# A change to a kernel

A Trainium2 kernel in Tile for eight cores. Each change is traced through the code before it is run; then its result is given, and at the end why.

## The inputs

From the reference program:

~~~python
D_MODEL = 1024
BATCH = 1
SEQ = 1024
DEPTH = 1
D_MIX = D_MODEL
HEAD_DIM = 64
ATTN_WIDTH = D_MIX // 2
CONV_WIDTH = D_MIX - ATTN_WIDTH
N_HEADS = ATTN_WIDTH // HEAD_DIM
N_KV_HEADS = 2
GQA_GROUP = N_HEADS // N_KV_HEADS
KV_WIDTH = N_KV_HEADS * HEAD_DIM
N_CONV_GROUPS = CONV_WIDTH // HEAD_DIM
WINDOW = 128
CONV_K = 3
IN_WIDTH = ATTN_WIDTH + 2 * KV_WIDTH + 3 * CONV_WIDTH
N_KEYS = 128
N_EXPERTS = N_KEYS * N_KEYS
PEER_HEADS = 8
PEER_TOPK = 16
D_KEY = 256
D_HALF = D_KEY // 2
PEER_CHUNK = 128
EPS = 1e-6
NEG = -1e30
kernel_name = "hybrid_swa_sink_shortconv_peer_adaln"
_drawn_inputs = setup_float32
def setup_float32(seed: int = 0) -> dict:
    key = jax.random.key(0)
    ks = jax.random.split(key, 20)
    D = D_MODEL
    f32 = jnp.float32
    return {
        "x": jax.random.normal(ks[0], (BATCH, SEQ, D), f32),
        "c": jax.random.normal(ks[1], (BATCH, D), f32),
        "w_ada": jax.random.normal(ks[2], (D, 6 * D), f32) * D ** -0.5,
        "b_ada": jax.random.normal(ks[3], (6 * D,), f32) * 0.02,
        "norm1_g": 1.0 + 0.02 * jax.random.normal(ks[4], (D,), f32),
        "w_in": jax.random.normal(ks[5], (D, IN_WIDTH), f32) * D ** -0.5,
        "b_in": jax.random.normal(ks[6], (IN_WIDTH,), f32) * 0.02,
        "attn_sinks": jax.random.normal(ks[7], (N_HEADS,), f32) * 0.5,
        "conv_w": jax.random.normal(ks[8], (CONV_K, CONV_WIDTH), f32) * CONV_K ** -0.5,
        "attn_out_g": 1.0 + 0.02 * jax.random.normal(ks[9], (ATTN_WIDTH,), f32),
        "conv_out_g": 1.0 + 0.02 * jax.random.normal(ks[10], (CONV_WIDTH,), f32),
        "w_out": jax.random.normal(ks[11], (D_MIX, D), f32) * D_MIX ** -0.5,
        "b_out": jax.random.normal(ks[12], (D,), f32) * 0.02,
        "norm2_g": 1.0 + 0.02 * jax.random.normal(ks[13], (D,), f32),
        "w_query": jax.random.normal(ks[14], (D, PEER_HEADS * D_KEY), f32) * D ** -0.5,
        "peer_keys1": jax.random.normal(ks[15], (PEER_HEADS, N_KEYS, D_HALF), f32) * D_HALF ** -0.5,
        "peer_keys2": jax.random.normal(ks[16], (PEER_HEADS, N_KEYS, D_HALF), f32) * D_HALF ** -0.5,
        "peer_u": jax.random.normal(ks[17], (N_EXPERTS, D), f32) * D ** -0.5,
        "peer_v": jax.random.normal(ks[18], (N_EXPERTS, D), f32) * PEER_HEADS ** -0.5,
        "final_g": 1.0 + 0.02 * jax.random.normal(ks[19], (D,), f32),
    }
def setup_float32(seed=0):
    import zlib
    import numpy as np
    out = dict(_drawn_inputs(seed))
    spreads = {}
    factors = {'norm1_g': 2.99,
     'b_in': 2.671,
     'attn_sinks': 173.701,
     'attn_out_g': 14.636,
     'conv_out_g': 14.258,
     'b_out': 10.459,
     'norm2_g': 10.682,
     'final_g': 21.519}
    for name, (base, spread) in spreads.items():
        noise = np.random.default_rng([zlib.crc32(name.encode()), seed]).standard_normal(out[name].shape)
        drawn = base * np.exp(spread * noise) if base else spread * noise
        out[name] = __import__('jax').numpy.asarray(drawn.astype(out[name].dtype))
    for name, factor in factors.items():
        out[name] = (out[name] * factor).astype(out[name].dtype)
    return out
def setup_inputs():
    return {k: jnp.asarray(v).astype(jnp.bfloat16) for k, v in setup_float32(0).items()}
~~~

## The kernel

This version passes the check below. Parts that the changes do not touch are left out, as marked.

~~~python
from concourse import mybir
import concourse.bass as bass
BF = mybir.dt.bfloat16
F16 = mybir.dt.float16
F32 = mybir.dt.float32
I32 = mybir.dt.int32
ALU = mybir.AluOpType
ACT = mybir.ActivationFunctionType
AX = mybir.AxisListType
C8 = ("core_a", "core_b", "hbm")
RG = [list(range(8))]
BIG = 1e30
EPS = 1e-6
def input_shard_spec():
    return {
        "w_ada": (None, C8),
        "b_ada": (C8,),
        "w_query": (None, C8),
        "peer_keys1": (C8, None, None),
        "peer_keys2": (C8, None, None),
        "peer_u": (C8, None),
        "peer_v": (C8, None),
    }
class DmaPacer:
    def __init__(self, tc, limit):
        self.tc, self.limit, self.past, self.acked = tc, limit, [], -1
# ... lines 27 to 40 left out
    def after(self, d, other):
        self.tc.add_manual_dep(
            d.ins,
            other.ins.name,
            mybir.DependencyInfo(mybir.DependencyClass.Sync, mybir.DependencyReason.DATA),
            reason="pace",
        )
def kernel(tc, ins, outs):
    nc = tc.nc
    out = outs[0]
    x = ins["x"]
    v, s, g, pe = nc.vector, nc.scalar, nc.gpsimd, nc.tensor
    with (
        tc.sbuf_pool(name="const", bufs=1) as cp,
        tc.sbuf_pool(name="big", bufs=1) as bp_,
        tc.psum_pool(name="ps", bufs=4) as pp,
        tc.tile_pool(name="dram", bufs=1, space=bass.MemoryType.DRAM) as dp,
        tc.manual_schedule(engines={mybir.EngineType.PE, mybir.EngineType.Activation, mybir.EngineType.DVE, mybir.EngineType.Pool, mybir.EngineType.SP}),
    ):
        def pbig(shape, dt=F32):
            return pp.tile(shape, dt, name="pbig", tag="pbig", bufs=4)
        K = 1024
        OFF = dict(
            win=0, xo=36 * K, xp=38 * K, xn=40 * K, hT=44 * K, dgw=161 * K, hall=0, wrecv=16 * K, ya=0,
            wada=48 * K, wout=60 * K, cg=113 * K, z=119 * K, ysq=121 * K, yg=123 * K, junk=76 * K, vt=48 * K,
            wq=149 * K, gt=81 * K, prin=149 * K, recv=95 * K, recv7=111 * K, iota16=89 * K, iota128=85 * K, a1=93 * K, a2=101 * K,
            ug=113 * K,
            unat=81 * K, keysn=153 * K, lsend=154 * K, lrecv=155 * K, wsend=149 * K,
            x1T=161 * K, h2T=165 * K, keyT=167 * K, fg=171 * K + 512, x1r=167 * K + 512,
            xT=109 * K, xb=173 * K, x1=173 * K, dg=177 * K, pr=177 * K, pT=181 * K, qT=185 * K, kT=186 * K, vv=164 * K, mixT=187 * K,
            osq=189 * K, on=191 * K, yc=192 * K, yr=125 * K, x1q=177 * K, xr=179 * K, x1g=183 * K, mg=187 * K,
            qr=36 * K, pk=38 * K, pk2=42 * K, oh0=181 * K, oh1=177 * K,
            t16_0=185 * K, t16_1=185 * K + 512, vl0=186 * K, vl1=186 * K + 512, ii0=187 * K, ii1=187 * K + 512,
            ib0=188 * K, ib1=188 * K + 256, cand=188 * K + 512, cand2=190 * K + 128, t16c=191 * K + 768,
            lists=192 * K + 256, pa0=193 * K, pa1=193 * K + 512, pb0=194 * K, pb1=194 * K + 256, gv=194 * K + 512, lT=161 * K, ltok=156 * K,
            y=181 * K, fjunk=185 * K, yo=187 * K,
        )
        class BP:
            def tile(self, shape, dt, name, bufs=1):
                return bp_.tile(shape, dt, name=name, tag=name, bufs=bufs, offset=OFF[name])
        bp = BP()
        def psm(shape, dt=F32):
            return pp.tile(shape, dt, name="psm", tag="psm", bufs=4)
        def pbig(shape, dt=F32):
            return pp.tile(shape, dt, name="pbig", tag="pbig", bufs=4)
        jmp = cp.tile([128, 128], F32, name="jmp")
        g.iota(jmp[:], pattern=[[1, 128]], base=0, channel_multiplier=-1, allow_small_or_imprecise_dtypes=True)
        epst = cp.tile([128, 1], F32, name="epst")
        g.memset(epst[:], EPS)
        ftab = cp.tile([128, 8], F32, name="ftab")
        g.memset(ftab[:], 0.0)
        g.memset(ftab[:, 0:1], 1.0)
        ada = cp.tile([128, 8, 6], F32, name="ada")
        ada_cc = tc.collective(replica_groups=RG, shared_outs=[ada[:]], sems=1)
        cc_ = ada_cc.__enter__()
        rows0 = cp.tile([14, 128], BF, name="rows0")
        s.dma_start(out=rows0[0:8, :], in_=ins["c"][0, :].rearrange("(k p) -> k p", p=128))
        s.dma_start(out=rows0[8:14, :], in_=ins["b_ada"][:].rearrange("(k p) -> k p", p=128))
        s.preload_act_table_set("natural_log_exp_and_others")
        pace = DmaPacer(tc, 1400 * 1024)
        wada = bp.tile([128, 8, 768], BF, name="wada")
        w_ada_v = ins["w_ada"].rearrange("(k p) n -> p k n", p=128)
        for q in range(4):
            pace(nc.sync, wada[:, 2 * q : 2 * q + 2, :], w_ada_v[:, 2 * q : 2 * q + 2, :])
        pid = nc.sync.partition_id()
        xo = bp.tile([128, 1024], BF, name="xo")
        xp = bp.tile([128, 1024], BF, name="xp")
        nc.sync.dma_start(out=xo[:], in_=x[0, bass.ds(pid * 128, 128), :])
        pace(nc.sync, xp[:], x[0, bass.ds(((pid + 7) % 8) * 128, 128), :])
        flag = cp.tile([128, 1], F32, name="flag")
        nc.sync.dma_start(out=flag[:], in_=ftab[:, bass.ds(pid, 1)])
        rows = cp.tile([62, 128], BF, name="rows")
        def vrow(r0, n, src):
            g.dma_start(out=rows[r0 : r0 + n, :], in_=src)
# ... lines 115 to 124 left out
        win = bp.tile([128, 8, 2304], BF, name="win")
        w_in_v = ins["w_in"].rearrange("(k p) n -> p k n", p=128)
        for q in range(2):
            pace(nc.sync, win[:, 2 * q : 2 * q + 2, 0:512], w_in_v[:, 2 * q : 2 * q + 2, 0:512])
        bv = cp.tile([128, 128], BF, name="bv")
        nc.sync.dma_start(out=bv[:], in_=b_in[640:768].partition_broadcast(128))
        sinks = cp.tile([128, 8], BF, name="sinks")
        nc.sync.dma_start(out=sinks[:], in_=ins["attn_sinks"][:].partition_broadcast(128))
        idb = cp.tile([128, 128], BF, name="idb")
        idh = cp.tile([128, 128], F16, name="idh")
        idf = cp.tile([128, 128], F32, name="idf")
        for t_ in (idb, idh, idf):
            v.tensor_scalar(out=t_[:], in0=jmp[:], scalar1=0.0, scalar2=None, op0=ALU.is_equal)
        onesb = cp.tile([128, 128], BF, name="onesb")
        v.memset(onesb[:], 1.0)
        halfs = cp.tile([128, 128], BF, name="halfs")
# ... lines 141 to 143 left out
        means = cp.tile([128, 128], BF, name="means")
        v.memset(means[:], 1.0 / 1024)
        mask = cp.tile([128, 256], BF, name="mask")
# ... lines 147 to 149 left out
        BANKS = (0, 3, 1, 2)
        def mask_mm(n):
            sp = pbig([128, 2, 256])
            pe.matmul(sp[:], lhsT=idb[:], rhs=mask[:].unsqueeze(1).to_broadcast([128, 2, 256]), start=True, stop=False)
            banks[n] = (4 * (n // 2) + n % 2, sp)
        def rsqrt(out, in_, r=slice(0, 128), bias=epst):
            s.activation(out=out, in_=in_, func=ACT.Ln, bias=bias[r, 0:1])
            s.activation(out=out, in_=out, func=ACT.Exp, scale=-0.5)
        def keep_warm(n, bank=pbig):
            warm = bank([128, 512])
            for _ in range(n):
                pe.matmul(warm[:], lhsT=idb[:], rhs=onesb[:].unsqueeze(1).to_broadcast([128, 4, 128]), start=True, stop=True)
# ... lines 162 to 164 left out
        vc0 = cp.tile([128, 8], F32, name="vc0")
        v.tensor_copy(out=vc0[:], in_=vp0[:, 0:8])
        badab = cp.tile([128, 6], BF, name="badab")
# ... lines 168 to 170 left out
        t1 = cp.tile([128, 8], F32, name="t1")
# ... lines 172 to 174 left out
        sil = cp.tile([128, 8], F16, name="sil")
        v.tensor_tensor(out=sil[:], in0=t1[:], in1=cc, op=ALU.mult)
        ss = cp.tile([128, 2], F32, name="ss")
        rs = cp.tile([128, 2], F32, name="rs")
        xns = []
        ssd = [cp.tile([128, 1], F32, name="ssd%d" % i) for i in range(2)]
        def norm_sq(i, xt):
            junk = bp.tile([128, 1024], BF, name="junk")
            s.activation(out=junk[:, 0:512], in_=xt[:, 0:512], func=ACT.Square, scale=1.0 / 32, accum_out=ss[:, i : i + 1])
            v.tensor_tensor_reduce(
                out=junk[:, 512:], in0=xt[:, 512:], in1=xt[:, 512:], scale=1.0 / 1024, scalar=EPS, op0=ALU.mult, op1=ALU.add, accum_out=ssd[i][:])
        def norm_ln(i):
            s.activation(out=rs[:, i : i + 1], in_=ss[:, i : i + 1], func=ACT.Ln, bias=ssd[i][:, 0:1])
        def norm_exp(i):
            s.activation(out=rs[:, i : i + 1], in_=rs[:, i : i + 1], func=ACT.Exp, scale=-0.5)
        def norm_x(i, xt):
            xn = bp.tile([128, 1024], F16, name="xn", bufs=2)
            v.tensor_scalar(out=xn[:], in0=xt[:], scalar1=rs[:, i : i + 1], scalar2=None, op0=ALU.mult)
            return xn
        hps = [pbig([128, 4, 256], F16) for _ in range(2)]
        def x_transpose(i, xn):
            for k in range(8):
                pe.transpose(hps[k // 4][:, k % 4, 128 * (1 - i) : 256 - 128 * i], xn[:, 128 * k : 128 * k + 128], idh[:])
        aps = psm([128, 6])
        def ada_mm(q):
            if q == 0:
                pe.matmul(aps[:], lhsT=idb[:], rhs=badab[:], start=True, stop=False)
            for k in (2 * q, 2 * q + 1):
                for j in range(6):
                    pe.matmul(aps[:, j : j + 1], lhsT=wada[:, k, 128 * j : 128 * j + 128], rhs=sil[:, k : k + 1], start=False, stop=(k == 7 and j == 5))
# ... lines 205 to 208 left out
        fold = cp.tile([128, 4, 64], BF, name="fold")
        v.memset(fold[:], 0.0)
        same = cp.tile([128, 128], F32, name="same")
        grp = cp.tile([128, 32], F32, name="grp")
        with nc.allow_low_precision(reason="one nonzero term"):
            for c in range(4):
                v.tensor_reduce(
                    out=fold[:, c, c::4], in_=idf[:].rearrange("p (r t) -> p t r", r=8), axis=AX.X, op=ALU.add)
        v.tensor_reduce(out=grp[:], in_=idf[:].rearrange("p (g c) -> p g c", c=4), axis=AX.X, op=ALU.add)
        v.tensor_scalar(
            out=same[:].rearrange("p (g c) -> p g c", c=4), in0=grp[:].unsqueeze(2).to_broadcast([128, 32, 4]),
            scalar1=1.0 / 1024, scalar2=None, op0=ALU.mult)
        amine = cp.tile([128, 6], F32, name="amine")
        v.tensor_copy(out=amine[:], in_=aps[:])
        inc = cc_.remote_dma_broadcast_einops(ada[:], amine[:], remote_sem=cc_.sems[0], repeat="R p k -> S p R k")
        iotab = cp.tile([128, 128], BF, name="iotab")
        sent = g.iota(iotab[:], pattern=[[1, 128]], base=0, channel_multiplier=0, allow_small_or_imprecise_dtypes=True)
        n_before = len(pace.past)
        for q in range(2, 4):
            pace(nc.sync, win[:, 2 * q : 2 * q + 2, 0:512], w_in_v[:, 2 * q : 2 * q + 2, 0:512])
        for q in range(2):
            pace(nc.sync, win[:, 4 * q : 4 * q + 4, 512:768], w_in_v[:, 4 * q : 4 * q + 4, 512:768])
        for h in range(2):
            for kh in range(2):
                ks = slice(4 * kh, 4 * kh + 4)
                for gi in range(3):
                    cs = slice(768 + 512 * gi + 256 * h, 1024 + 512 * gi + 256 * h)
                    pace(nc.sync, win[:, ks, cs], w_in_v[:, ks, cs])
        pace.after(pace.past[n_before][0], sent)
        keep_warm(4)
# ... lines 239 to 243 left out
        norm_exp(1)
        xTps = pbig([128, 8, 128], BF)
        for k in range(8):
            pe.transpose(xTps[:, k, :], xo[:, 128 * k : 128 * k + 128], idb[:])
        vc = cp.tile([128, 62], F32, name="vc")
        fnot = cp.tile([128, 1], F32, name="fnot")
        v.tensor_scalar(out=fnot[:], in0=flag[:], scalar1=-1.0, scalar2=1.0, op0=ALU.mult, op1=ALU.add)
        fbig = cp.tile([128, 1], F32, name="fbig")
# ... lines 252 to 261 left out
        xT = bp.tile([128, 8, 128], BF, name="xT")
        s.copy(out=xT[:], in_=xTps[:])
        dgw = bp.tile([128, 12, 128], F16, name="dgw")
        for i in (0, 4, 8, 1, 5, 9, 2, 6, 10, 3, 7, 11):
            g.tensor_scalar(out=dgw[:, i, :], in0=idh[:], scalar1=vc[:, 42 + i : 43 + i], scalar2=None, op0=ALU.mult)
        iotai = cp.tile([128, 4, 128], I32, name="iotai")
        g.iota(iotai[:], pattern=[[0, 4], [1, 128]], base=0, channel_multiplier=0)
        cpos = cp.tile([128, 8, 50], I32, name="cpos")
# ... lines 270 to 278 left out
        gs1 = cp.tile([128, 8], F32, name="gs1")
        v.scalar_tensor_tensor(out=gs1[:], in0=adf[:, 8:16], scalar=1.0, in1=vc[:, 0:8], op0=ALU.add, op1=ALU.mult)
        adh = cp.tile([128, 8], F16, name="adh")
        v.tensor_copy(out=adh[:], in_=adf[:, 40:48])
        g2 = cp.tile([128, 1024], F16, name="g2")
        for n in BANKS[:2]:
            mask_mm(n)
        vbd = cp.tile([128, 4], F32, name="vbd")
        v.tensor_tensor(out=vbd[:], in0=vc[:, 22:26], in1=vc[:, 26:30], op=ALU.subtract)
        hT = bp.tile([128, 8, 256], F16, name="hT")
        korder = (0, 4, 1, 5, 2, 3, 6, 7)
        for k in korder:
            src = hps[k // 4][:, k % 4, :]
            if k >= 4:
                s.activation(out=hT[:, k, :], in_=src, func=ACT.Identity, scale=gs1[:, k : k + 1], bias=adf[:, k : k + 1])
            else:
                v.tensor_scalar(out=hT[:, k, :], in0=src, scalar1=gs1[:, k : k + 1], scalar2=adf[:, k : k + 1], op0=ALU.mult, op1=ALU.add)
        nkb = cp.tile([128, 1], F32, name="nkb")
        v.tensor_scalar(out=nkb[:], in0=vc[:, 20:21], scalar1=-0.125, scalar2=None, op0=ALU.mult)
        nsink = cp.tile([128, 8], F32, name="nsink")
        v.tensor_scalar(out=nsink[:], in0=sinks[:], scalar1=-1.0, scalar2=None, op0=ALU.mult)
        gb = cp.tile([128, 8], F32, name="gb")
        v.tensor_tensor(out=gb[:], in0=adf[:, 16:24], in1=vc[:, 54:62], op=ALU.mult)
        xb = bp.tile([128, 8, 128], F32, name="xb")
        v.tensor_tensor(out=xb[:], in0=xT[:], in1=gb[:].unsqueeze(2).to_broadcast([128, 8, 128]), op=ALU.add)
        wout = bp.tile([128, 8, 1024], BF, name="wout")
        w_out_v = ins["w_out"].rearrange("(k p) n -> p k n", p=128)
        for q in (2, 0, 1, 3):
            pace(nc.sync, wout[:, 2 * q : 2 * q + 2, :], w_out_v[:, 2 * q : 2 * q + 2, :])
        u_v = ins["peer_u"].rearrange("(k p) n -> p k n", p=128)
        unat = []
        def load_u(n):
            for _ in range(n):
                q = len(unat)
                ut = bp.tile([128, 2, 1024], BF, name="unat", bufs=8)
                pace(nc.sync, ut[:], u_v[:, 2 * q : 2 * q + 2, :])
                unat.append(ut)
        load_u(5)
        qps = psm([128, 4, 128])
        qT = bp.tile([128, 4, 128], F16, name="qT")
        for n, k in enumerate(korder):
            for c in range(4):
                pe.matmul(
                    qps[:, c, :], lhsT=win[:, k, 128 * c : 128 * c + 128], rhs=hT[:, k, 128:256],
                    start=(n == 0 and c == 0), stop=(n == 7 and c == 3))
        v.tensor_tensor(out=qT[:], in0=qps[:], in1=vc[:, 16:20].unsqueeze(2).to_broadcast([128, 4, 128]), op=ALU.add)
        kps_ = psm([128, 256])
        for n, k in enumerate(korder):
            pe.matmul(kps_[:], lhsT=win[:, k, 512:640], rhs=hT[:, k, :], start=(n == 0), stop=(n == 7))
        kT = bp.tile([128, 2, 256], F16, name="kT")
        lo, hi = slice(0, 64), slice(64, 128)
        s.activation(out=kT[:, 0, :], in_=kps_[:], func=ACT.Identity, scale=-0.125, bias=nkb[:, 0:1])
        v.tensor_copy(out=kT[hi, 1, :], in_=kT[lo, 0, :])
        v.tensor_copy(out=kT[lo, 1, :], in_=kT[hi, 0, :])
        for n in BANKS[2:]:
            mask_mm(n)
        g2ps = [psm([128, 4, 128]) for _ in range(2)]
        for d in range(8):
            pe.matmul(g2ps[d // 4][:, d % 4, :], lhsT=adh[:, d : d + 1].to_broadcast([128, 128]), rhs=idh[:], start=True, stop=True)
        for hf in range(2):
            s.copy(out=g2[:, 512 * hf : 512 * hf + 512], in_=g2ps[hf][:].rearrange("p a b -> p (a b)"))
        for n in BANKS:
            hd = hi if n % 2 else lo
# ... lines 342 to 347 left out
        den = cp.tile([128, 8], F32, name="den")
        sk = cp.tile([128, 8], F32, name="sk")
        pr = bp.tile([128, 8, 256], BF, name="pr")
        pT = bp.tile([128, 8, 2, 128], BF, name="pT")
        negm = cp.tile([128, 8], F32, name="negm")
        def softmax(i):
            h0, sp = banks[i]
            hs = slice(h0, h0 + 3, 2)
            v.tensor_reduce(out=negm[:, hs], in_=sp[:], axis=AX.X, op=ALU.min)
            v.tensor_tensor(out=negm[:, hs], in0=negm[:, hs], in1=nsink[:, hs], op=ALU.min)
            for j in range(2):
                h = h0 + 2 * j
                s.activation(out=pr[:, h, :], in_=sp[:, j, :], func=ACT.Exp, scale=-1.0, bias=negm[:, h : h + 1], accum_out=den[:, h : h + 1])
        yc = bp.tile([128, 4, 128], F32, name="yc")
        yg = bp.tile([128, 4, 128], F32, name="yg")
        z = bp.tile([128, 4, 130], F16, name="z")
        def conv_mm(c, between=None):
            cu = psm([128, 512])
            for i in range(2):
                w0 = 1280 + 512 * i + 128 * c
                for k in range(8):
                    pe.matmul(cu[:, 130 * i : 130 * i + 130], lhsT=win[:, k, w0 : w0 + 128], rhs=hT[:, k, 126:256], start=(k == 0), stop=(k == 7))
                if between and i == 0:
                    between()
            for k in range(8):
                w0 = 768 + 128 * c
                pe.matmul(cu[:, 260:390], lhsT=win[:, k, w0 : w0 + 128], rhs=hT[:, k, 126:256], start=(k == 0), stop=(k == 7))
            return cu
        def conv_z(c, cu):
            cg = bp.tile([128, 2, 130], F32, name="cg", bufs=4)
            gates, bias = cu[:, 0:390].rearrange("p (s n) -> p s n", n=130)[:, 0::2, :], vc[:, 26 + c : 27 + c]
            if c < 1:
                v.tensor_scalar(out=cg[:], in0=gates, scalar1=bias, scalar2=None, op0=ALU.add)
            else:
                s.activation(out=cg[:], in_=gates, func=ACT.Identity, bias=bias)
            v.tensor_scalar(out=cg[:, 0, 0:2], in0=cg[:, 0, 0:2], scalar1=fnot[:, 0:1], scalar2=None, op0=ALU.mult)
            v.scalar_tensor_tensor(
                out=z[:, c, :], in0=cu[:, 130:260], scalar=vc[:, 30 + c : 31 + c], in1=cg[:, 0, :], op0=ALU.add, op1=ALU.mult)
            return cg
        def conv_taps(c, cu):
            for t in range(3):
                pe.matmul(cu[:, 0:128], lhsT=dgw[:, 4 * t + c, :], rhs=z[:, c, t : t + 128], start=(t == 0), stop=(t == 2))
        def conv_y(c, cu, bg):
            v.scalar_tensor_tensor(
                out=yc[:, c, :], in0=bg[:, 1, 2:130], scalar=vbd[:, c : c + 1], in1=cu[:, 0:128], op0=ALU.add, op1=ALU.mult)
            g.tensor_scalar(out=yg[:, c, :], in0=yc[:, c, :], scalar1=vc[:, 38 + c : 39 + c], scalar2=None, op0=ALU.mult)
        def p_transpose(i, eng=v.tensor_copy):
            h0 = banks[i][0]
            tp = pbig([128, 2, 2, 128], BF)
            for j in range(2):
                for jj in range(2):
                    pe.transpose(tp[:, j, jj, :], pr[:, h0 + 2 * j, 128 * jj : 128 * jj + 128], idb[:])
            eng(out=pT[:, h0 : h0 + 3 : 2], in_=tp[:])
        def u_turn(e):
            tp = (pbig if e in (3, 4) or e > 9 else psm)([128, 8, 128], BF)
            for k in range(8):
                pe.transpose(tp[:, k, :], unat[e // 2][:, e % 2, 128 * k : 128 * k + 128], idb[:])
            return tp
        def conv_sq(c0, n):
            ysq = bp.tile([128, 2, 128], BF, name="ysq", bufs=2)
            s.activation(out=ysq[:, 0:n], in_=yc[:, c0 : c0 + n, :], func=ACT.Square)
            return ysq
        def conv_mean(n, ysq):
            yss = psm([128, 256])
            pe.matmul(yss[:, 0 : 128 * n], lhsT=halfs[:], rhs=ysq[:, 0:n].rearrange("p a b -> p (a b)"), start=True, stop=True)
            return yss
        def conv_out_scale(c0, n, yss):
            rsqrt(yr[:, c0 : c0 + n, :].rearrange("p a b -> p (a b)"), yss[:, 0 : 128 * n])
        def conv_out_mul(c0, n):
            v.tensor_tensor(out=mixT[:, 4 + c0 : 4 + c0 + n, :], in0=yg[:, c0 : c0 + n, :], in1=yr[:, c0 : c0 + n, :], op=ALU.mult)
        def conv_out(c0, n, yss):
            conv_out_scale(c0, n, yss)
            conv_out_mul(c0, n)
        yr = bp.tile([128, 4, 128], F32, name="yr")
        mixT = bp.tile([128, 8, 128], F16, name="mixT")
# ... lines 423 to 425 left out
        vv = bp.tile([128, 2, 128], F16, name="vv")
# ... lines 427 to 434 left out
        bgs[1] = conv_z(1, cus[1])
        p_transpose(BANKS[2], s.copy)
        p_transpose(BANKS[3], s.copy)
        conv_taps(0, cus[0])
        conv_y(0, cus[0], bgs[0])
# ... lines 440 to 442 left out
        yss = conv_mean(2, ysq)
        ops_ = pbig([128, 8, 64])
        for h0 in (0, 5, 1, 4):
            for j in range(2):
# ... lines 447 to 451 left out
        den2 = cp.tile([128, 8], F32, name="den2")
        v.scalar_tensor_tensor(out=den2[:], in0=den[:], scalar=64.0 * EPS, in1=den[:], op0=ALU.mult, op1=ALU.mult)
        osq = bp.tile([128, 8, 64], F32, name="osq")
        s.activation(out=osq[:], in_=ops_[:], func=ACT.Square)
        oss = cp.tile([128, 8], F32, name="oss")
# ... lines 457 to 461 left out
        fac = cp.tile([128, 8], F32, name="fac")
        s.activation(out=fac[:], in_=oss[:], func=ACT.Ln, scale=1.0 / 64)
        s.activation(out=fac[:], in_=fac[:], func=ACT.Exp, scale=-0.5)
        on = bp.tile([128, 512], F16, name="on")
        def scale_o(hf):
            hs = slice(4 * hf, 4 * hf + 4)
            v.tensor_tensor(
                out=on[:].rearrange("p (h e) -> p h e", h=8)[:, hs], in0=ops_[:, hs],
                in1=fac[:, hs].unsqueeze(2).to_broadcast([128, 4, 64]), op=ALU.mult,
            )
# ... lines 472 to 474 left out
        ysq = conv_sq(2, 1)
        def o_turn(hf):
            onT = psm([128, 2, 128], F16)
            for c in range(2):
                pe.transpose(onT[:, c, :], on[:, 256 * hf + 128 * c : 256 * hf + 128 * c + 128], idh[:])
            return onT
        def o_gain(hf, onT):
            v.tensor_tensor(
                out=mixT[:, 2 * hf : 2 * hf + 2, :], in0=onT[:], in1=vc[:, 34 + 2 * hf : 36 + 2 * hf].unsqueeze(2).to_broadcast([128, 2, 128]), op=ALU.mult)
        mps = [pbig([128, 4, 128]) for _ in range(2)]
        def out_phase(ks, first=False, last=False, ds=range(8)):
            for d in ds:
                o_ = mps[d // 4][:, d % 4, :]
                cs = slice(128 * d, 128 * d + 128)
                for k in ks:
                    pe.matmul(o_, lhsT=wout[:, k, cs], rhs=mixT[:, k, :], start=(first and k == ks[0] and d % 4 == 0), stop=(last and k == ks[-1] and d % 4 == 3))
# ... lines 491 to 508 left out
        ug = bp.tile([128, 18, 1024], BF, name="ug")
        uT = [ug[:, e + 2, :].rearrange("p (k f) -> p k f", k=8) for e in range(16)]
        def u_transpose(e, eng=None):
            tp = u_turn(e)
            if eng is v:
                v.tensor_copy(out=uT[e], in_=tp[:])
            else:
                s.copy(out=uT[e], in_=tp[:])
        gs2 = cp.tile([128, 8], F32, name="gs2")
        v.scalar_tensor_tensor(out=gs2[:], in0=adf[:, 32:40], scalar=1.0, in1=vc[:, 8:16], op0=ALU.add, op1=ALU.mult)
        x1T = bp.tile([128, 8, 128], F32, name="x1T")
        x1q = bp.tile([128, 8, 128], BF, name="x1q")
        out_phase((2, 3))
        for ds in (range(4), range(4, 8)):
            out_phase((6, 7), last=True, ds=ds)
        for d in range(8):
            v.scalar_tensor_tensor(
                out=x1T[:, d, :], in0=mps[d // 4][:, d % 4, :], scalar=adf[:, 16 + d : 17 + d], in1=xb[:, d, :], op0=ALU.mult, op1=ALU.add)
        for ds in (slice(0, 4), slice(4, 6), slice(6, 8)):
            s.activation(out=x1q[:, ds, :], in_=x1T[:, ds, :], func=ACT.Square)
        u_t = [u_turn(e) for e in range(3)]
        keyT = bp.tile([128, 2, 128], BF, name="keyT")
        ssp = psm([128, 128])
        for d in range(8):
            pe.matmul(ssp[:], lhsT=means[:], rhs=x1q[:, d, :], start=(d == 0), stop=(d == 7))
        x1ps = [pbig([128, 4, 128]) for _ in range(2)]
        for d in range(8):
            pe.transpose(x1ps[d // 4][:, d % 4, :], x1T[:, d, :], idf[:])
        u_t += [u_turn(3), u_turn(4)]
        x1 = bp.tile([128, 8, 128], F32, name="x1")
        def x1_copy(hf):
            s.copy(out=x1[:, 4 * hf : 4 * hf + 4, :], in_=x1ps[hf][:])
        def u_copy(e, tp, eng):
            if eng is v:
                v.tensor_copy(out=uT[e], in_=tp[:])
            else:
                s.copy(out=uT[e], in_=tp[:])
        rsB = cp.tile([128, 128], F32, name="rsB")
        h2T = bp.tile([128, 4, 8, 32], F16, name="h2T")
        x1g = bp.tile([128, 8, 128], F32, name="x1g")
        for ds in (slice(0, 4), slice(4, 8)):
            v.tensor_tensor(out=x1g[:, ds, :], in0=x1T[:, ds, :], in1=gs2[:, ds].unsqueeze(2).to_broadcast([128, 4, 128]), op=ALU.mult)
        rsqrt(rsB[:], ssp[:])
        u_copy(0, u_t[0], v)
        x1_copy(0)
        xr = bp.tile([128, 8, 128], F32, name="xr")
        hall = bp.tile([128, 4, 8, 8, 32], F16, name="hall")
        hall_cc = tc.collective(replica_groups=RG, shared_outs=[hall[:, q] for q in range(4)], sems=4)
        cc_ = hall_cc.__enter__()
        hall_inc = []
        for q0, nq in ((0, 1), (1, 1), (2, 2)):
            ts = slice(32 * q0, 32 * (q0 + nq))
            v.tensor_tensor(
                out=xr[:, :, ts], in0=x1g[:, :, ts], in1=rsB[:, ts].unsqueeze(1).to_broadcast([128, 8, 32 * nq]), op=ALU.mult)
            v.tensor_tensor(
                out=h2T[:, q0 : q0 + nq].rearrange("p q k t -> p k q t"), in0=xr[:, :, ts].rearrange("p k (q t) -> p k q t", q=nq),
                in1=adf[:, 24:32].unsqueeze(2).unsqueeze(3).to_broadcast([128, 8, nq, 32]), op=ALU.add)
            for q in range(q0, q0 + nq):
                hall_inc.append(cc_.remote_dma_broadcast_einops(
                    hall[:, q], h2T[:, q], remote_sem=cc_.sems[q], repeat="R p k t -> S p R k t"))
        mark = cp.tile([128, 1], F32, name="mark")
        h2T_done = g.memset(mark[:], 0.0)
        u_copy(1, u_t[1], s)
        u_copy(2, u_t[2], s)
        x1_copy(1)
        for q in range(4):
            cc_.wait_inc(cc_.sems[q], hall_inc[q], acquire=[hall[:, q]])
        hall_cc.__exit__(None, None, None)
        n_before = len(pace.past)
        wq = bp.tile([128, 8, 256], BF, name="wq")
        pace(nc.sync, wq[:], ins["w_query"].rearrange("(k p) n -> p k n", p=128))
        keysn = bp.tile([128, 2, 128], BF, name="keysn")
        for i, nm in enumerate(("peer_keys1", "peer_keys2")):
            nc.sync.dma_start(out=keysn[:, i], in_=ins[nm][0])
        load_u(3)
        pace.after(pace.past[n_before][0], h2T_done)
        fg = bp.tile([128, 256], BF, name="fg")
        for c in range(4):
            nc.sync.dma_start(out=fg[c::4, :], in_=ins["final_g"][256 * c : 256 * c + 256].partition_broadcast(32))
        vt = bp.tile([128, 16, 1024], BF, name="vt")
        pv_v = ins["peer_v"].rearrange("(k p) n -> p k n", p=128)
        for q in range(8):
            pace(nc.sync, vt[:, 2 * q : 2 * q + 2, :], pv_v[:, 2 * q : 2 * q + 2, :])
        for e in range(3, 5):
            u_copy(e, u_t[e], s if e % 2 else v)
        x1d = dp.tile([128, 1024], F32, name="x1d")
        nc.sync.dma_start(out=x1d[:], in_=x1[:].rearrange("p a b -> p (a b)"))
        x1r = bp.tile([128, 4, 256], F32, name="x1r")
        for par in range(2):
            nc.sync.dma_start(
                out=x1r[64 * par : 64 * par + 64],
                in_=x1d[:].rearrange("(q s a) (c n) -> s (a c) q n", q=4, s=2, c=4)[par])
        t16 = [bp.tile([128, 8, 16], F32, name="t16_%d" % i) for i in range(2)]
        def q_group(hf, i):
            qp = psm([128, 4, 128])
            for k in range(8):
                pe.matmul(
                    qp[:].rearrange("p r (h t) -> p r h t", h=2), lhsT=wq[:, k, 128 * i : 128 * i + 128],
                    rhs=hall[:, :, 4 * hf : 4 * hf + 4, k, :].rearrange("p h r t -> p r h t"),
                    start=(k == 0), stop=(k == 7))
            qr = bp.tile([128, 4, 128], F16, name="qr", bufs=2)
            s.copy(out=qr[:], in_=qp[:])
            return qr
        def score_group(hf, i, qr):
            sp = psm([128, 4, 128])
            for hh in range(4):
                pe.matmul(sp[:, hh, :], lhsT=qr[:, hh, :], rhs=keyT[:, i, :], start=True, stop=True)
            pk = bp.tile([128, 4, 128], F32, name="pk", bufs=2)
            v.scalar_tensor_tensor(
                out=pk[:].bitcast(I32), in0=sp[:].bitcast(I32), scalar=-128, in1=iotai[:],
                op0=ALU.bitwise_and, op1=ALU.bitwise_or,
            )
            pk2 = bp.tile([128, 4, 128], F32, name="pk2", bufs=2)
            hd = range(4)
            tt = [t16[i][:, 4 * hf + hh, :] for hh in hd]
            for hh in hd:
                v.max(out=tt[hh][:, 0:8], in_=pk[:, hh, :])
            for hh in hd:
                v.match_replace(out=pk2[:, hh, :], in_to_replace=tt[hh][:, 0:8], in_values=pk[:, hh, :], imm_value=-3e38)
            for hh in hd:
                v.max(out=tt[hh][:, 8:16], in_=pk2[:, hh, :])
        gel = ug[:, 0:16, :]
        def a_part(e, q0, nq, bank):
            cs = slice(256 * (q0 % 2), 256 * (q0 % 2) + 256 * nq)
            for k in range(8):
                pe.matmul(bank[:, cs], lhsT=uT[e][:, k, :], rhs=hall[:, q0 : q0 + nq, :, k, :], start=(k == 0), stop=(k == 7))
        def a_gelu(e, hf, bank):
            s.activation(
                out=gel[:, e, :].rearrange("p (r q t) -> p q r t", r=8, q=4)[:, 2 * hf : 2 * hf + 2],
                in_=bank[:].rearrange("p (q r t) -> p q r t", q=2, r=8), func=ACT.Gelu)
        def a_block(e, halves=(0, 1)):
            for hf in halves:
                bank = pbig([128, 512])
                a_part(e, 2 * hf, 2, bank)
                a_gelu(e, hf, bank)
        for e in range(5, 8):
            u_transpose(e, v if e < 7 else s)
        early = [pbig([128, 512]) for _ in range(2)]
        for q in range(2):
            for e in range(2):
                a_part(e, q, 1, early[e])
        u_transpose(8, v)
        u_transpose(9, v)
        for e in range(2):
            a_gelu(e, 0, early[e])
        a_block(0, (1,))
        kps = psm([128, 2, 128], BF)
        for i in range(2):
            pe.transpose(kps[:, i, :], keysn[:, i, :], idb[:])
        v.tensor_copy(out=keyT[:], in_=kps[:])
        qr0 = q_group(0, 0)
        qr1 = q_group(0, 1)
        score_group(0, 0, qr0)
        score_group(0, 1, qr1)
        qr0 = q_group(1, 0)
        a_block(1, (1,))
        score_group(1, 0, qr0)
        qr1 = q_group(1, 1)
        u_transpose(10)
        u_transpose(11)
        score_group(1, 1, qr1)
        a_block(2)
        for e in range(12, 16):
            u_transpose(e)
        iota128 = bp.tile([128, 16, 128], BF, name="iota128")
        g.iota(iota128[:], pattern=[[1, 16], [0, 128]], base=0, channel_multiplier=0, allow_small_or_imprecise_dtypes=True)
        iota16 = bp.tile([128, 128, 16], BF, name="iota16")
        g.iota(iota16[:], pattern=[[1, 128], [0, 16]], base=0, channel_multiplier=0, allow_small_or_imprecise_dtypes=True)
        vals, idx = [], []
        for i in range(2):
            vl = bp.tile([128, 8, 16], F32, name="vl%d" % i)
            v.tensor_scalar(out=vl[:].bitcast(I32), in0=t16[i][:].bitcast(I32), scalar1=-128, scalar2=None, op0=ALU.bitwise_and)
            ii = bp.tile([128, 8, 16], I32, name="ii%d" % i)
            v.tensor_scalar(out=ii[:], in0=t16[i][:].bitcast(I32), scalar1=127, scalar2=None, op0=ALU.bitwise_and)
            ib = bp.tile([128, 16, 8], BF, name="ib%d" % i)
            v.tensor_copy(out=ib[:], in_=ii[:].rearrange("p h k -> p k h"))
            vals.append(vl)
            idx.append(ib)
        cand = bp.tile([128, 8, 50], F32, name="cand")
        o = 0
        for a in range(8):
            n = nb[a]
            v.tensor_tensor(
                out=cand[:, :, o : o + n], in0=vals[0][:, :, a : a + 1].to_broadcast([128, 8, n]),
                in1=vals[1][:, :, 0:n], op=ALU.add,
            )
# ... lines 695 to 700 left out
        cand2 = bp.tile([128, 8, 50], F32, name="cand2")
        t16c = bp.tile([128, 8, 16], F32, name="t16c")
# ... lines 703 to 708 left out
        lists = bp.tile([128, 3, 128], BF, name="lists")
        ti = t16c[:].rearrange("p h k -> p k h").bitcast(I32)
        for i in range(2):
            pa = bp.tile([128, 16, 8], I32, name="pa%d" % i)
# ... lines 713 to 716 left out
            pb = bp.tile([128, 128], BF, name="pb%d" % i)
            v.tensor_copy(out=pb[:], in_=pa[:].rearrange("p k h -> p (k h)"))
            oh = bp.tile([128, 16, 128], BF, name="oh%d" % i)
            v.tensor_tensor(out=oh[:], in0=pb[:].unsqueeze(1).to_broadcast([128, 16, 128]), in1=iota128[:], op=ALU.is_equal)
            ohv = oh[:].rearrange("p a (k h) -> p a k h", k=16)
            v.tensor_tensor(out=ohv, in0=ohv, in1=idx[i][:].unsqueeze(2).to_broadcast([128, 16, 16, 8]), op=ALU.mult)
            for n in (8, 4, 2):
                v.tensor_tensor(out=oh[:, 0:n, :], in0=oh[:, 0:n, :], in1=oh[:, n : 2 * n, :], op=ALU.add)
            v.tensor_tensor(out=lists[:, i, :], in0=oh[:, 0, :], in1=oh[:, 1, :], op=ALU.add)
        FIRST = 8
        for e in range(3, 6):
            a_block(e)
        gv = bp.tile([128, 8, 16], F32, name="gv")
        v.tensor_scalar(out=gv[:].bitcast(I32), in0=t16c[:].bitcast(I32), scalar1=-256, scalar2=None, op0=ALU.bitwise_and)
        gm = cp.tile([128, 8, 1], F32, name="gm")
        v.tensor_copy(out=gm[:], in_=gv[:, :, 0:1])
        v.tensor_tensor(out=gv[:], in0=gv[:], in1=gm[:].to_broadcast([128, 8, 16]), op=ALU.subtract)
        s.activation(out=gv[:], in_=gv[:], func=ACT.Exp)
        gsum = cp.tile([128, 8], F32, name="gsum")
        v.tensor_reduce(out=gsum[:], in_=gv[:], axis=AX.X, op=ALU.add)
        v.reciprocal(out=gsum[:], in_=gsum[:])
        v.tensor_tensor(
            out=lists[:, 2, :].rearrange("p (k h) -> p h k", h=8), in0=gv[:],
            in1=gsum[:].unsqueeze(2).to_broadcast([128, 8, 16]), op=ALU.mult,
        )
        lsend = bp.tile([128, 8, 3, 16], BF, name="lsend")
        v.tensor_copy(out=lsend[:], in_=lists[:].rearrange("p i (k r) -> p r i k", k=16))
        lrecv = bp.tile([128, 8, 3, 16], BF, name="lrecv")
        with tc.collective(replica_groups=RG, shared_outs=[lrecv[:]], sems=1) as cc_:
            inc = cc_.remote_dma_broadcast_einops(
                lrecv[:].rearrange("p r i k -> p r (i k)"), lsend[:].rearrange("p r i k -> p r (i k)"),
                remote_sem=cc_.sems[0], rearrange="R p S a -> S p R a")
            cc_.wait_inc(cc_.sems[0], inc, acquire=[lrecv[:]])
        a_block(6)
        wrecv = bp.tile([128, 8, 8, 16, 16], BF, name="wrecv")
        def one_hots(p):
            a1 = bp.tile([128, 128, 16], BF, name="a1", bufs=2)
            a2 = bp.tile([128, 128, 16], BF, name="a2", bufs=2)
            sel = [lT[:, i, 16 * p : 16 * p + 16].unsqueeze(1).to_broadcast([128, 128, 16]) for i in range(3)]
            v.tensor_tensor(out=a1[:], in0=sel[0], in1=iota16[:], op=ALU.is_equal)
            v.tensor_tensor(out=a2[:], in0=sel[1], in1=iota16[:], op=ALU.is_equal)
            v.tensor_tensor(out=a1[:], in0=sel[2], in1=a1[:], op=ALU.mult)
            return a1, a2
        ohs = []
        wincs = []
        with tc.collective(replica_groups=RG, shared_outs=[wrecv[:, p] for p in range(8)], sems=8) as cc_:
            def w_piece(p):
                a1, a2 = ohs[p]
                ws = bp.tile([128, 128, 16], BF, name="wsend", bufs=3)
                for t4 in range(4):
                    wp = psm([128, 4, 128])
                    for t in range(4):
                        tt = 4 * t4 + t
                        pe.matmul(wp[:, t, :], lhsT=a2[:, :, tt], rhs=a1[:, :, tt], start=True, stop=True)
                    s.copy(out=ws[:, :, 4 * t4 : 4 * t4 + 4], in_=wp[:].rearrange("p t i -> p i t"))
                wincs.append(cc_.remote_dma_broadcast_einops(
                    wrecv[:, p], ws[:], remote_sem=cc_.sems[p], rearrange="R p (S a) t -> S p R a t"))
            a_block(7)
            ltok = bp.tile([128, 3, 128], BF, name="ltok")
            v.tensor_copy(out=ltok[:].rearrange("p i (h k) -> p h i k", h=8), in_=lrecv[:])
            lps = psm([128, 3, 128], BF)
            for i in range(3):
                pe.transpose(lps[:, i, :], ltok[:, i, :], idb[:])
            lT = bp.tile([128, 3, 128], BF, name="lT")
            v.tensor_copy(out=lT[:], in_=lps[:])
            ohs.append(one_hots(0))
            for e in range(FIRST, 16):
                a_block(e)
                p = e - FIRST
                if p < 7:
                    ohs.append(one_hots(p + 1))
                w_piece(p)
            for p in range(8):
                cc_.wait_inc(cc_.sems[p], wincs[p], acquire=[wrecv[:, p]])
        recv = bp.tile([128, 4, 8, 256], BF, name="recv")
        recv7 = bp.tile([128, 1024], BF, name="recv7")
        y = bp.tile([128, 256], F32, name="y")
        fjunk = bp.tile([128, 256], BF, name="fjunk")
        yo = bp.tile([128, 256], BF, name="yo")
        fs = cp.tile([128, 1], F32, name="fs")
        fr = cp.tile([128, 1], F32, name="fr")
        ya = bp.tile([128, 4, 8, 256], BF, name="ya")
        s.preload_act_table_set("natural_log_exp_and_others")
        out_v = out[0].rearrange("(r q p) (c n) -> q (p c) r n", q=4, p=32, c=4)
        def gate_mul(p, parts=((0, 16),)):
            gt = bp.tile([128, 16, 8, 16], BF, name="gt", bufs=3)
            for a, b in parts:
                v.tensor_tensor(
                    out=gt[:, a:b], in0=gel.rearrange("p e (r t) -> p e r t", r=8)[:, a:b, :, 16 * p : 16 * p + 16],
                    in1=wrecv[:, p].rearrange("p r a t -> p a r t")[:, a:b], op=ALU.mult,
                )
            return gt
        rincs = {}
        with tc.collective(
            replica_groups=RG, shared_outs=[recv[:], recv7[:], ya[:]], sems=15,
        ) as cc_:
            def pieces(p):
                return ((0, 512), (512, 768), (768, 1024)) if p == 7 else ((0, 512), (512, 1024))
            def mm2(p, gt, between):
                pr_ = bp.tile([128, 1024], BF, name="prin", bufs=3)
                between(-1)
                for i, (a, b) in enumerate(pieces(p)):
                    op_ = pbig([128, 512])
                    for e in range(16):
                        pe.matmul(
# ... lines 822 to 834 left out
            def half(p):
                return slice(64 * (p % 2), 64 * (p % 2) + 64)
            def add_up(q, ps):
                for p in ps:
                    cc_.wait_inc(cc_.sems[p], rincs[p], acquire=[recv[half(p), q]])
                r = slice(half(ps[0]).start, half(ps[-1]).stop)
                v.tensor_reduce(out=y[r], in_=recv[r, q].rearrange("p r n -> p n r"), axis=AX.X, op=ALU.add)
                v.tensor_tensor(out=y[r], in0=y[r], in1=x1r[r, q, :], op=ALU.add)
                s.activation(out=fjunk[r], in_=y[r], func=ACT.Square, accum_out=fs[r])
            def add_up_last():
                r = slice(64, 128)
                sums = psm([128, 256])
                for key in (7, 8, 9):
                    a, b, inc = rincs[key]
                    cc_.wait_inc(cc_.sems[key], inc, acquire=[recv7[:, a:b]])
                    for c in range(a // 256, b // 256):
                        pe.matmul(sums[r, :], lhsT=fold[:, c, :], rhs=recv7[:, 256 * c : 256 * c + 256], start=(c == 0), stop=(c == 3))
                v.tensor_tensor(out=y[r], in0=sums[r, :], in1=x1r[r, 3, :], op=ALU.add)
                s.activation(out=fjunk[r], in_=y[r], func=ACT.Square, accum_out=fs[r])
            def final(q, key, r=slice(0, 128)):
                tot = psm([128, 1])
                pe.matmul(tot[r], lhsT=same[r, r], rhs=fs[r], start=True, stop=True)
                rsqrt(fr[r], tot[r], r)
                v.scalar_tensor_tensor(out=yo[r], in0=y[r], scalar=fr[r, 0:1], in1=fg[r], op0=ALU.mult, op1=ALU.mult)
                inc = cc_.remote_dma_broadcast_einops(ya[r, q], yo[r], remote_sem=cc_.sems[key], repeat="R p n -> S p R n")
                cc_.wait_inc(cc_.sems[key], inc, acquire=[ya[r, q]])
                nc.sync.dma_start(out=out_v[q, r], in_=ya[r, q])
            def behind(p, i):
                if i == -1 and p == 7:
                    add_up(3, (6,))
                elif i == 0 and p and p % 2 == 0:
                    add_up(p // 2 - 1, (p - 2, p - 1))
                elif i == 1 and p and p % 2 == 0:
                    final(p // 2 - 1, 9 + p // 2)
# ... lines 869 to 877 left out
~~~

## The check

Each version is built for the chip and then run in the instruction-level simulator with its race detector on. The run must end, and the outputs must be finite and agree with the reference within bounds. A version can fail by a data race, a semaphore race, a deadlock, NaN or inf, wrong values, a read of memory that it has not written, or a refusal by the build. The simulator fills memory that was never written with NaN and refuses most reads of bytes that still belong to an earlier tile. Tile gives a tile its slot at its first write; tiles of one tag take their slots in the order in which the code first writes them, while other ready work may be reordered; a deadlock over slots is found when the kernel is built.

## Change 1, to the kernel above

~~~diff
--- before.py
+++ after.py
@@ -72,7 +72,7 @@
             qr=36 * K, pk=38 * K, pk2=42 * K, oh0=181 * K, oh1=177 * K,
             t16_0=185 * K, t16_1=185 * K + 512, vl0=186 * K, vl1=186 * K + 512, ii0=187 * K, ii1=187 * K + 512,
             ib0=188 * K, ib1=188 * K + 256, cand=188 * K + 512, cand2=190 * K + 128, t16c=191 * K + 768,
-            lists=192 * K + 256, pa0=193 * K, pa1=193 * K + 512, pb0=194 * K, pb1=194 * K + 256, gv=194 * K + 512, lT=161 * K, ltok=156 * K,
+            lists=192 * K + 256, pa0=193 * K, pa1=193 * K + 512, pb0=194 * K, pb1=194 * K + 256, gv=194 * K + 512, lT=165 * K, ust=177 * K, ltok=156 * K,
             y=181 * K, fjunk=185 * K, yo=187 * K,
         )
         class BP:
@@ -531,13 +531,7 @@
         ssp = psm([128, 128])
         for d in range(8):
             pe.matmul(ssp[:], lhsT=means[:], rhs=x1q[:, d, :], start=(d == 0), stop=(d == 7))
-        x1ps = [pbig([128, 4, 128]) for _ in range(2)]
-        for d in range(8):
-            pe.transpose(x1ps[d // 4][:, d % 4, :], x1T[:, d, :], idf[:])
         u_t += [u_turn(3), u_turn(4)]
-        x1 = bp.tile([128, 8, 128], F32, name="x1")
-        def x1_copy(hf):
-            s.copy(out=x1[:, 4 * hf : 4 * hf + 4, :], in_=x1ps[hf][:])
         def u_copy(e, tp, eng):
             if eng is v:
                 v.tensor_copy(out=uT[e], in_=tp[:])
@@ -550,7 +544,6 @@
             v.tensor_tensor(out=x1g[:, ds, :], in0=x1T[:, ds, :], in1=gs2[:, ds].unsqueeze(2).to_broadcast([128, 4, 128]), op=ALU.mult)
         rsqrt(rsB[:], ssp[:])
         u_copy(0, u_t[0], v)
-        x1_copy(0)
         xr = bp.tile([128, 8, 128], F32, name="xr")
         hall = bp.tile([128, 4, 8, 8, 32], F16, name="hall")
         hall_cc = tc.collective(replica_groups=RG, shared_outs=[hall[:, q] for q in range(4)], sems=4)
@@ -570,7 +563,6 @@
         h2T_done = g.memset(mark[:], 0.0)
         u_copy(1, u_t[1], s)
         u_copy(2, u_t[2], s)
-        x1_copy(1)
         for q in range(4):
             cc_.wait_inc(cc_.sems[q], hall_inc[q], acquire=[hall[:, q]])
         hall_cc.__exit__(None, None, None)
@@ -591,13 +583,6 @@
             pace(nc.sync, vt[:, 2 * q : 2 * q + 2, :], pv_v[:, 2 * q : 2 * q + 2, :])
         for e in range(3, 5):
             u_copy(e, u_t[e], s if e % 2 else v)
-        x1d = dp.tile([128, 1024], F32, name="x1d")
-        nc.sync.dma_start(out=x1d[:], in_=x1[:].rearrange("p a b -> p (a b)"))
-        x1r = bp.tile([128, 4, 256], F32, name="x1r")
-        for par in range(2):
-            nc.sync.dma_start(
-                out=x1r[64 * par : 64 * par + 64],
-                in_=x1d[:].rearrange("(q s a) (c n) -> s (a c) q n", q=4, s=2, c=4)[par])
         t16 = [bp.tile([128, 8, 16], F32, name="t16_%d" % i) for i in range(2)]
         def q_group(hf, i):
             qp = psm([128, 4, 128])
@@ -668,8 +653,6 @@
         u_transpose(11)
         score_group(1, 1, qr1)
         a_block(2)
-        for e in range(12, 16):
-            u_transpose(e)
         iota128 = bp.tile([128, 16, 128], BF, name="iota128")
         g.iota(iota128[:], pattern=[[1, 16], [0, 128]], base=0, channel_multiplier=0, allow_small_or_imprecise_dtypes=True)
         iota16 = bp.tile([128, 128, 16], BF, name="iota16")
@@ -741,6 +724,14 @@
         )
         lsend = bp.tile([128, 8, 3, 16], BF, name="lsend")
         v.tensor_copy(out=lsend[:], in_=lists[:].rearrange("p i (k r) -> p r i k", k=16))
+        for e in range(12, 16):
+            ut = bp.tile([128, 1024], BF, name="ust", bufs=4)
+            v.transpose(out=ut[:], in_=unat[e // 2][:, e % 2, :])
+            for i in range(4):
+                for j in range(4):
+                    nc.sync.dma_start(
+                        out=uT[e][32 * j : 32 * j + 32, :, 32 * i : 32 * i + 32],
+                        in_=ut[32 * i : 32 * i + 32, :].rearrange("p (k m a) -> p m k a", k=8, m=4)[:, j])
         lrecv = bp.tile([128, 8, 3, 16], BF, name="lrecv")
         with tc.collective(replica_groups=RG, shared_outs=[lrecv[:]], sems=1) as cc_:
             inc = cc_.remote_dma_broadcast_einops(
@@ -785,6 +776,20 @@
                 p = e - FIRST
                 if p < 7:
                     ohs.append(one_hots(p + 1))
+                if p == 2:
+                    x1 = bp.tile([128, 1024], F32, name="x1")
+                    v.transpose(out=x1[:], in_=x1T[:].rearrange("p k t -> p (k t)"))
+                    x1d = dp.tile([128, 1024], F32, name="x1d")
+                    for i in range(4):
+                        for j in range(4):
+                            nc.sync.dma_start(
+                                out=x1d[32 * j : 32 * j + 32, :].rearrange("t (k i a) -> t i k a", k=8, i=4)[:, i],
+                                in_=x1[32 * i : 32 * i + 32, :].rearrange("p (k m a) -> p m k a", k=8, m=4)[:, j])
+                    x1r = bp.tile([128, 4, 256], F32, name="x1r")
+                    for par in range(2):
+                        nc.sync.dma_start(
+                            out=x1r[64 * par : 64 * par + 64],
+                            in_=x1d[:].rearrange("(q s a) (c n) -> s (a c) q n", q=4, s=2, c=4)[par])
                 w_piece(p)
             for p in range(8):
                 cc_.wait_inc(cc_.sems[p], wincs[p], acquire=[wrecv[:, p]])
~~~

### Trace

1. The hunks in order.
 - OFF: lT moves from 161K to 165K; new ust at 177K.
 - x1ps, its eight PE transposes, x1 and `x1_copy` go. Two pbig allocations leave the rotation.
 - Both `x1_copy` calls go.
 - The x1d and x1r DMAs go from this place.
 - `u_transpose(e)` for e 12..15 goes: four pbig tiles, PE transposes and ScalarE copies.
 - After the lsend copy: four ust tiles, four `v.transpose`, 64 sync DMAs into uT[12..15].
 - In the loop at p == 2: x1 [128,1024] F32 at 173K, a `v.transpose` of x1T, 16 DMAs to x1d, two DMAs to x1r.

2. Bytes of lT and x1T. x1T is 8*128*4 = 4096 B, 161K to 165K. It is now read at p == 2, after lT is written. At its old offset lT would have claimed x1T's bytes. At 165K lT is 3*128*2 = 768 B, up to 165K+768, clear of x1T and of keyT at 167K. It lies on h2T (4*8*32*2 = 2048 B, 165K to 167K).
 Can lT be written while a send still reads h2T? The sends are `cc_.remote_dma_broadcast_einops(hall[:, q], h2T[:, q], ...)`, accessors of the h2T tile, and Tile's release of a tile depends on all its accessors. lT's first write, `v.tensor_copy(out=lT[:], in_=lps[:])`, takes the bytes after that release. The sends also precede the `lrecv` exchange by far. No cycle arises, as the sends wait only on h2T and earlier work.

3. Other owners of 161K to 165K: dgw (3K from 161K) and vv (512 B at 164K). Both were finished before x1T's first write. wsend is 149K plus 3*4K, ending at 161K exactly. x1T stays whole until e = 10.

4. ust: 1024*2 = 2K a slot, four slots, 177K to 185K. Earlier owners include oh1 (177K to 181K), oh0 (181K to 185K), xr and parts of x1g. The last oh use, `v.tensor_tensor(out=lists[:, i, :], ...)`, stands ahead of the new transposes on VectorE, and releases cover it. Four tiles in four slots never wait on one another. The next owner is y at 181K, in the last phase. Its first write must follow the release of ust slot 2, which waits for that slot's sixteen DMA reads. These depend on nothing later. t16_0 begins at 185K, the first byte after ust.

5. unat now lives longer. Slots of 4K from 81K: unat[6] is 105K to 109K, unat[7] 109K to 113K. Between its load and the new reads, iota128 (85K to 89K) and iota16 (89K to 93K) take only slots 1 and 2. a2 is 101K to 109K, so a2 slot 1 shares unat[6]'s bytes. `ohs.append(one_hots(0))` writes slot 0 (101K); slot 1 comes with `one_hots(1)` at e = 8, after the transposes of e = 12 and 13 in VectorE's order. recv (95K to 111K) and recv7 (111K to 113K) are later still. Nothing overwrites unat[6..7] first.

6. Is the block transpose arranged into a full one? The Trainium skill's VectorE page states that the DVE transposes 32x32 blocks independently. So ut[32i+r, 128k+32m+a] = unat[32i+a, 128k+32m+r]. The DMA takes m = j and writes uT[32j+r, k, 32i+a]. The wanted value, from `u_turn`, is uT[q, k, t] = unat[t, 128k+q]; with q = 32j+r and t = 32i+a this agrees. First trip i=j=0: partitions 0..31, columns 0..31 of each k. Middle i=1, j=2: rows 64..95, columns 32..63. Last i=j=3: rows 96..127, columns 96..127. Sixteen blocks cover 128 x 8 x 128. Both sides are [32, 8, 32], partition in dim 0, the last dim contiguous, same dtype.

7. ug: uT[e] is ug[e+2], so the DMAs write ug[14..17]. gel[e] is ug[e]. Before the DMAs, gelu has written ug[0..5] in code order; `a_block(6)` onward follows. PE first reads uT[12] in `a_block(12)`, at e = 12, and Tile orders it behind the sixteen DMAs. `a_gelu(14)` overwrites uT[12] only after a_block(12)'s matmuls, a tracked WAR. Two DMAs to one uT write disjoint bytes, so the lack of order between DMAs, which the skill's DMA page warns of, does not matter here.

8. x1: 4096 B from 173K to 177K, previously xb, last read when x1T was formed. The transpose gives x1[32i+r, 128k+32m+a] = x1T[32i+a, k, 32m+r], which is channel 128k+32i+a, token 32m+r. The store with m = j goes to x1d[32j+r, 128k+32i+a]. That is token by channel, as the removed PE path produced. i=j=0 covers tokens 0..31, channels 0..31 of every k; i=3, j=3 covers tokens 96..127, channels 96..127. All of x1d is written before the x1r reads. Order through DRAM: x1d is a Tile tile, so the reads wait on the stores' completions, which is the wait the DMA page asks for. Runs are 128 B, below the 512 B line-rate size; those bytes are disjoint, and this costs speed.

9. x1r: 4K from 167K+512 to 171K+512, between keyT's end (167K+512) and fg's start. Both DMAs fill 64 partitions. Its first reader is `in1=x1r[r, q, :]` in `add_up`, after the loop in code order, so no unwritten read. Names: x1 was used only by the removed lines; the loop variables i and j do not touch e or p.

10. Operands of `v.transpose`: SBUF to SBUF, one input, 2-D, multiples of 32 both ways. The cases are bf16 and fp32. The skill's alternative-transpose table asks only that both dims divide by 32; it does not name a dtype limit for the DVE. The fp32 case is thus unconfirmed rather than excluded.

11. PSUM rotation. mps takes two pbig slots; u_turn(3) and u_turn(4) now take the other two instead of following x1ps. `early` then needs mps's slots, whose last read is the x1T computation on VectorE, earlier. `a_block(0, (1,))` takes u_turn(3)'s slot, released by `u_copy(3, ...)`, written before it. Removing four later tiles only shifts slots. psm allocations are unaffected.

12. SP order: 64 DMAs wait for VectorE transposes that wait on nothing from SP later than load_u(3). The x1d DMAs wait for the transpose at p == 2, which needs x1T and xb's bytes. VectorE there stands after `one_hots(3)`, whose a1/a2 slots are freed by w_piece(1) in the preceding trip. So no cycle is found. Lines 822 to 834 (mm2) and `__call__` are left out and nothing changed rests on them visibly.

13. Forecast: no fault stands. The riskiest new access is the late read of x1T, closed by `lT=165 * K`; next comes the block placement, closed by the index algebra of steps 6 and 8. The remaining doubt is the fp32 DVE transpose and the long train of small DMAs. A pass is expected.

Verdict before the run: it passes the check (chance of passing: 80 in 100).

### Result

The version deadlocked.

~~~text
concourse.bass_interp.DeadlockException: Deadlock detected!
Tile iota128_1221 (needed by I-1222, InstIota from kernel.py::657) is waiting for a slot of tag 'iota128' (without tag= or offset=, a tile's tag is its name) of pool 'big' (bufs=1); live tiles on the bytes of that tag's free slots: unat_925.
If tiles on the same bytes must be live at the same time, give one of them other bytes, for example with offset= or a larger ring window.
Core 0, ins I-1224, InstIota from kernel.py::659 deadlocked waiting for instruction I-1222, InstIota from kernel.py::657 to start in instruction I-1224
Core 0, ins I-1280, InstTensorTensor from kernel.py::703 deadlocked waiting for instruction I-1222, InstIota from kernel.py::657 to complete in instruction I-1280
Core 0, ins I-1281, InstTensorTensor from kernel.py::705 deadlocked waiting for instruction I-1280, InstTensorTensor from kernel.py::703 to complete in instruction I-1281
Core 0, ins I-1282, InstTensorTensor from kernel.py::707 deadlocked waiting for instruction I-1281, InstTensorTensor from kernel.py::705 to complete in instruction I-1282
Core 0, ins I-1282, InstTensorTensor from kernel.py::707 deadlocked waiting for instruction I-1280, InstTensorTensor from kernel.py::703 to complete in instruction I-1282
Core 0, ins I-1283, InstTensorTensor from kernel.py::707 deadlocked waiting for instruction I-1282, InstTensorTensor from kernel.py::707 to complete in instruction I-1283
Core 0, ins I-1283, InstTensorTensor from kernel.py::707 deadlocked waiting for instruction I-1281, InstTensorTensor from kernel.py::705 to complete in instruction I-1283
Core 0, ins I-1283, InstTensorTensor from kernel.py::707 deadlocked waiting for instruction I-1280, InstTensorTensor from kernel.py::703 to complete in instruction I-1283
Core 0, ins I-1284, InstTensorTensor from kernel.py::707 deadlocked waiting for instruction I-1282, InstTensorTensor from kernel.py::707 to complete in instruction I-1284
[cut]
~~~

## Trying a fix

The message says iota128 cannot get its bytes, 85K to 89K, because unat_925 is live there. These are unat's slot 1, which step 5 gives to unat[1]. But a tile takes any free slot of its tag at its first write, not the slot of its index, and a late tile, unat[6] or unat[7], likely sits there. Its last reader is now `v.transpose(out=ut[:], in_=unat[e // 2][:, e % 2, :])`, set after the lists on VectorE; I-1280 and its followers need I-1222. That closes a cycle; the list is cut at I-1284. A repair can give iota128 bytes outside unat. 157K to 161K has no owner before wsend, first written after iota128's last read. iota16 may wait for the transposes: only `one_hots`, after them, reads it.

~~~diff
--- before.py
+++ after.py
@@ -64,5 +64,5 @@
             win=0, xo=36 * K, xp=38 * K, xn=40 * K, hT=44 * K, dgw=161 * K, hall=0, wrecv=16 * K, ya=0,
             wada=48 * K, wout=60 * K, cg=113 * K, z=119 * K, ysq=121 * K, yg=123 * K, junk=76 * K, vt=48 * K,
-            wq=149 * K, gt=81 * K, prin=149 * K, recv=95 * K, recv7=111 * K, iota16=89 * K, iota128=85 * K, a1=93 * K, a2=101 * K,
+            wq=149 * K, gt=81 * K, prin=149 * K, recv=95 * K, recv7=111 * K, iota16=89 * K, iota128=157 * K, a1=93 * K, a2=101 * K,
             ug=113 * K,
             unat=81 * K, keysn=153 * K, lsend=154 * K, lrecv=155 * K, wsend=149 * K,
~~~

iota128 is 4096 B and ends at 161K, where x1T begins; wq, keysn, lsend, lrecv and ltok end below 157K, so it no longer waits for any unat slot and the lists can run. wsend's last slot waits only for the finished lists. If iota16 at 89K meets a late unat tile, it holds Pool until transposes that need nothing later from Pool. The fp32 transpose and the small DMAs, never reached so far, remain the main risk. Chance of passing: 77 in 100.

The patched version passed the check.

The pass confirms that moving iota128 to 157K breaks the cycle, and that the fp32 transpose and the small DMAs pass the check (the patched version was not run on a chip). It does not show which of unat[6] and unat[7] held 85K. The patch cures the fault and gives up no part of the change. iota16 stays at 89K, inside unat's range, and may still wait for the transposes. Writing the four transposes ahead of iota128 would be another place, not run.

## Why change 1 failed

The rule, which rests on slots being given at first write out of a tag's free ones, is that a shared tag does not tie tile q to slot q. Before the change, `u_transpose(e)` for 12 to 15 stood before iota128 and waited for nothing that it feeds. Whichever slot a late tile had taken, its release could come first, so the shared bytes were safe.

On a chip. The build stops while the instructions are being ordered, so no program exists and nothing reaches a chip.

The trace in hindsight. Step 5 went wrong: "unat[6] is 105K to 109K, unat[7] 109K to 113K". At least one of the two sat at 85K, since no other unat tile is read after iota128's first write in the code. The step took the list index for the slot index and closed with "Nothing overwrites unat[6..7] first." The printed `name="unat", bufs=8` with one shared offset fixes only the range of slots, so a late tile in one of the low ones should have been asked about. Step 5 gave a2's slot 1 to the second `one_hots` by the same assumption; that did no harm, since every `one_hots` stands after these transposes on VectorE.

Step 12 looked for cycles only from SP and the p == 2 block. It said that the transposes "wait on nothing from SP later than load_u(3)" but did not ask what holds VectorE in front of them. Its "no cycle is found" therefore missed this one, and step 13's "no fault stands" fell with it. The index algebra of steps 6 and 8 is consistent with the patched version, which keeps those lines and passed.

To carry over. When a change moves the last read of a tile from a shared multi-buffer tag past the first write of another tile on that tag's byte range, treat the tile as able to sit in any slot that could be free when it was first written. Then check whether the late read waits, by its engine's order or through its data, for anything that needs the other tile.
